# A change to a kernel

A Trainium2 kernel in Tile. Each change is traced through the code before it is run; then its result is given, and at the end why.

## The inputs

From the reference program:

~~~python
D_MODEL = 1024
BATCH = 1
SEQ = 1024
DEPTH = 2
CTX_LEN = 256
GRID_W = 64
BLOCK = 128
WINDOW = 128
ROPE_BASE = 10000.0
NORM_EPS = 1e-6
NEG_INF = -1e30
F32 = jnp.float32
MIX_W = D_MODEL
RW_HEAD = 64
RW_W = MIX_W // 4
RW_HEADS = RW_W // RW_HEAD
RW_DECAY_LORA = 32
RW_ICLR_LORA = 32
RW_GATE_LORA = 64
RW_GN_EPS = 64e-5
DF_W = MIX_W // 4
DF_HEADS = 4
DF_V = DF_W // DF_HEADS
DF_QK = DF_V // 2
GQ_W = MIX_W - RW_W - DF_W
GQ_HEAD = 64
GQ_HEADS = GQ_W // GQ_HEAD
GQ_KV = 2
GQ_GROUP = GQ_HEADS // GQ_KV
D_FF = ((8 * D_MODEL // 3 + 127) // 128) * 128
IN_SIZES = (RW_W, RW_W, RW_W, RW_GATE_LORA, 2 * RW_DECAY_LORA, 2 * RW_ICLR_LORA,
            DF_HEADS * 2 * DF_QK, DF_HEADS * 2 * DF_QK, DF_W,
            GQ_HEADS * GQ_HEAD, GQ_KV * GQ_HEAD, GQ_KV * GQ_HEAD)
IN_W = sum(IN_SIZES)
kernel_name = 'hybrid_rwkv7_diffattn_swa_prefix_dit'
_first_inputs = setup_inputs
_narrow_inputs = setup_inputs
~~~

The reference program's inputs, by name, type and shape:

~~~text
x: float32 [1, 1024, 1024]
c: float32 [1, 1024]
ctx: float32 [1, 256, 1024]
c_ctx: float32 [1024]
ada_w: float32 [2, 1024, 6144]
ada_b: float32 [2, 6144]
norm_g: float32 [2, 4, 1024]
w_in: float32 [2, 1024, 2496]
w_out: float32 [2, 1024, 1024]
rw_conv: float32 [2, 3, 768]
rw_w0: float32 [2, 2, 256]
rw_w_up: float32 [2, 2, 32, 256]
rw_a0: float32 [2, 2, 256]
rw_a_up: float32 [2, 2, 32, 256]
rw_g_up: float32 [2, 64, 256]
rw_k_k: float32 [2, 256]
rw_k_a: float32 [2, 256]
rw_r_k: float32 [2, 4, 64]
rw_ln_g: float32 [2, 256]
rw_ln_b: float32 [2, 256]
df_lambda: float32 [2, 4, 32]
df_norm_g: float32 [2, 64]
gq_sink: float32 [2, 8]
ff_w_gate: float32 [2, 1024, 2816]
ff_w_up: float32 [2, 1024, 2816]
ff_w_down: float32 [2, 2816, 1024]
ff_conv_w: float32 [2, 3, 2816]
ff_conv_b: float32 [2, 2816]
~~~

## The kernel

This version passes the check below. Parts that the changes do not touch are left out, as marked.

~~~python
import math
from contextlib import ExitStack
import numpy as np
import concourse.bass as bass
import concourse.tile as tile
from concourse import mybir
from concourse._compat import with_exitstack
F32 = mybir.dt.float32
F32R = mybir.dt.float32r
BF16 = mybir.dt.bfloat16
I32 = mybir.dt.int32
AF = mybir.ActivationFunctionType
ALU = mybir.AluOpType
AX = mybir.AxisListType
PSUM = bass.MemoryType.PSUM
DRAM = bass.MemoryType.DRAM
D = 1024
T = 1280
NT = 10
NCTX = 2
KD = 8
DFF = 2816
NF = DFF // 128
NEPS = 1e-6
GEPS = 64e-5
CDEC = -0.5 * math.exp(-0.5)
NEG = -1e30
SEGS = ((0, 256), (256, 1024))
DEPTH = 2
IB = 1
QR = 'sync'
QA = 'sync'
QN = 'sync'
QI = 'gpsimd'
SA = (6, 4)
SB = (7, 7)
LAG = 2
VT = ((), (1,3))
YB = 2
QB = 1
PKB = 12
SHARE = 1.0
AHD = (0.3, 0.3)
AHG = (0.05, 0.05)
LEAD = (2, 2)
GQL = (2, 2)
ADS = (4, 4)
HPG = (0, 0)
HPA = (0, 0)
ABF = 8
NLO = "vp"
QF = "sync"
OPX = (1, 3, 5, 7)
VHB = 1
QSB = 3
PTB = 3
GPB = 4
TL = True
BASE = ("hA0", "fB", "x", "xj", "h")
DLD = (1, 1)
OPB = 1, 3, 3
ED = "p"
EX = "v"
EY = "v"
EZ = "p"
ES = "p"
EM = "v"
# ... lines 68 to 71 left out
HB = 2
MRB = "od"
UFB = "ds"
ODB = 1
XB = 2
RRB = 2
PCP = ()
GRAM = 2
ADB = 0
HPO = (4000, 1000)
INV = ('pvp', 'vpp')
RSP = ""
GXB = 2
GDL = (4, 4)
GHI = "v"
GLO = "p"
RT = "x", "x", "dr", "dh", "dl"
NX = 2
FA = 2
RB = 3
UB = 2
DF_HEADS = 4
DF_SCALE = 32 ** -0.5
LN2 = math.log(2.0)
GQ_SCALE = 64 ** -0.5
# ... lines 97 to 113 left out
    same = (t[:, None] // 64) == (t[None, :] // 64)
# ... lines 115 to 136 left out
    for nm, dim in (("df", 32), ("gq", 64)):
# ... lines 138 to 147 left out
class K:
    def __init__(self, ctx, tc, a, out, stop=None):
        self.ctx, self.tc, self.nc, self.a, self.out = ctx, tc, tc.nc, a, out
        self.stop = stop
        ec = ctx.enter_context
        self.cp = ec(tc.tile_pool(name="const", bufs=1))
        self.dp = ec(tc.tile_pool(name="dram", bufs=1, space=DRAM))
        self.sp = ec(tc.tile_pool(name="small", bufs=1))
        self.uid = 0
        self.rs = None
        self.banks, self.pools, self.mp = {}, {}, None
    def nm(self, p):
        self.uid += 1
        return f"{p}{self.uid}"
    def sbuf(self, name, tags=(), side="left"):
        es = ExitStack()
        p = es.enter_context(self.tc.tile_pool(name=name, bufs=1, reuse_waits="tile", side=side))
        for t in tags:
            self.pools[t] = p
            es.callback(self.pools.pop, t)
        if not tags:
            self.mp = p
        return es
    def psum(self, name, banks, side="left"):
        es = ExitStack()
        self.pp = p = es.enter_context(self.tc.tile_pool(name=name, bufs=1, space=PSUM, reuse_waits="tile", side=side))
        for n, (t, k) in banks.items():
            self.banks[n] = (p, t, k)
            es.callback(self.banks.pop, n, None)
        return es
    def al(self, tag, shape, bufs=1, dt=F32, n=None):
        return self.pools.get(tag, self.mp).tile(shape, dt, tag=tag, bufs=bufs, name=self.nm(n or tag))
    def sm(self, shape, tag, bufs=2, dt=F32):
        return self.sp.tile(shape, dt, tag=tag, bufs=bufs, name=self.nm(tag))
    def bk(self, n):
        pool, tag, bufs = self.banks[n if n in self.banks else None]
        return pool.tile([128, 512], F32, tag=tag, bufs=bufs, name=self.nm(n))
    def dram(self, shape, n):
        return self.dp.tile(shape, F32, name=n, tag=n)
    def load(self, out, in_, q=None):
        (q or self.nc.sync).dma_start(out=out, in_=in_)
    def rsqrt(self, y, ss, scale, eps, n, op1=ALU.add, tag="n"):
        v = self.nc.vector
        p = ss.shape[0]
# ... lines 192 to 198 left out
        for _ in range(3):
# ... lines 200 to 208 left out
    def split(self, hi, lo, src, eh, el):
        nc = self.nc
        if eh == "a":
            nc.scalar.activation(hi, src, AF.Copy)
        elif eh == "v":
            nc.vector.tensor_copy(hi, src)
        else:
            nc.gpsimd.tensor_copy(hi, src)
        e = nc.vector if el == "v" else nc.gpsimd
        e.tensor_tensor(out=lo, in0=src, in1=hi, op=ALU.subtract)
    def mm3(self, out, lh, ll, rh, rl, first, last):
        mm = self.nc.tensor.matmul
        mm(out, lh, rh, start=first, stop=False)
        mm(out, lh, rl, start=False, stop=False)
        mm(out, ll, rh, start=False, stop=last)
    def consts(self):
        nc, a = self.nc, self.a
        self.ident = self.cp.tile([128, 128], F32, name="ident", tag="ident")
# ... lines 227 to 238 left out
        self.scr_n = self.dram([3, 128 * 1024], "scr_n")
# ... lines 240 to 243 left out
        nc.scalar.activation(t, r, AF.Tanh, scale=0.5)
        nc.vector.tensor_scalar(out=t, in0=t, scalar1=1.0, scalar2=0.5, op0=ALU.add, op1=ALU.mult)
        nc.vector.tensor_tensor(out=t, in0=t, in1=r, op=ALU.mult)
        ps = self.bk("c")
        nc.tensor.transpose(ps[:, :16], t, self.ident[:16, :16])
        self.sT = self.cp.tile([128, 8, 2], F32, name="sT", tag="sT")
# ... lines 250 to 278 left out
    def ada_first(self):
# ... lines 280 to 304 left out
        A = self.sm([128, 2, 8], "modA", 2)
# ... lines 306 to 308 left out
    def modT(self, l, part):
# ... lines 310 to 315 left out
        ps = self.bk("modT")
# ... lines 317 to 319 left out
        A = self.sm([128, 2, 8], "modA", 2)
# ... lines 321 to 335 left out
        ps = self.bk("par")
# ... lines 337 to 359 left out
    def rw_consts2(self, l):
        nc, a = self.nc, self.a
        c = lambda n, sh, dt=F32: self.al(n, sh, 1, dt)
        self.Rb = [c(f"R{j}", [128, 4, 128]) for j in range(2)]
        for t in self.Rb:
            nc.gpsimd.memset(t, 0.0)
        self.lnp = c("lnp", [128, 2, 256])
        self.load(self.lnp[:, 0], a["rw_ln_g"][l].partition_broadcast(128))
        self.load(self.lnp[:, 1], a["rw_ln_b"][l].partition_broadcast(128))
        self.gup = c("gup", [64, 256])
        self.load(self.gup, a["rw_g_up"][l])
# ... lines 371 to 390 left out
    def mask(self, tag, r):
        m = self.al(tag, [128, 4])
        self.load(m[r:r + 8], self.a["k_mask8"])
        return m
    def gq_consts(self):
        self.mask8 = self.mask("mask8", 64)
        self.identr = self.al("identr", [128, 128], 1, F32R)
        self.nc.vector.tensor_copy(self.identr, self.ident)
        self.band3 = None
    def xsrc(self, i, t):
        if i < 0:
            if t < NCTX:
                return self.a["ctx"][0, t * 128:(t + 1) * 128, :]
            return self.a["x"][0, (t - NCTX) * 128:(t - NCTX + 1) * 128, :]
        return self.scr_x[i][t * 128:(t + 1) * 128, :]
    def norm_hT(self, *args, **kw):
        K.together(self.norm_steps(*args, **kw))
    def norm_rows(self, src, tiles):
# ... lines 409 to 426 left out
        return xs
    def norm_steps(self, src, tiles, A, SH, dst, one=None, hb=HB):
        nc = self.nc
        n = len(tiles)
# ... lines 431 to 443 left out
    GROUPS = (((2, 3, 4), (0, 1)), ((5, 6, 7), (8, 9)))
    def load_hT(self, *args):
        h = []
        K.together(self.load_steps(h, *args))
        return h
    def load_steps(self, h, src, g, half, A, SH):
        tiles = self.GROUPS[g][half]
        n = 128 * len(tiles)
        w = n
        h += [self.al("hB" if half else f"hA{g}", [128, 2, w], 8, F32R) for _ in range(KD)]
        yield from self.norm_steps(src, tiles, A, SH, lambda k: (h[k][:, 0], h[k][:, 1]))
    def wchunk(self, l, cols):
        out = []
        w2 = lambda k: (self.al("wr", [128, 512], 3), self.al("w", [128, 512], 22, F32R, "wh"),
                        self.al("w", [128, 512], 22, F32R, "wl"))
        K.together(self.wsteps(out, l, cols, w2))
        return out
    def wsteps(self, out, l, cols, slots):
        for k in range(KD):
            r, hi, lo = slots(k)
            w = 0
            for c0, n in cols:
                self.load(r[:, w:w + n], self.a["w_in"][l, k * 128:(k + 1) * 128, c0:c0 + n])
                w += n
            self.split(hi[:, :w], lo[:, :w], r[:, :w], "a", "v" if k % 2 else "p")
            out.append((hi, lo))
            yield
    def fm_proj(self, W, o, m, evac, g, halves):
        for i in halves:
            t0, n = self.GROUPS[g][i][0] * 128, len(self.GROUPS[g][i]) * 128
            ps = self.bk("fm")
            for k in range(KD):
                (wh, wl), h = W[k], self.h[i][k]
                self.mm3(ps[:m, :n], wh[:, o:o + m], wl[:, o:o + m], h[:, 0], h[:, 1], k == 0, k == KD - 1)
            evac(ps[:m, :n], slice(t0, t0 + n))
    def rw_proj(self, W, o, j, g, halves):
        def evac(ps, tok):
            st = self.al("stg", [128, 384], 4)[:, :tok.stop - tok.start]
            self.nc.scalar.activation(st, ps, AF.Copy)
            self.load(self.scr_raw[j][:, tok], st)
        self.fm_proj(W, o, 128, evac, g, halves)
    def rw_lora(self, W, o_gd, o_wd, g, halves):
        nc = self.nc
        def egd(ps, tok):
            st = self.al("stg", [128, 384], 4)[:64, :tok.stop - tok.start]
            nc.scalar.activation(st, ps, AF.Tanh, scale=0.5)
            nc.gpsimd.tensor_scalar(out=st, in0=st, scalar1=1.0, scalar2=0.5, op0=ALU.add, op1=ALU.mult)
            self.load(self.scr_sg[:, tok], st)
        def ewa(ps, tok):
            st = self.al("stg", [128, 384], 4)[:, :tok.stop - tok.start]
            nc.scalar.activation(st[0:64], ps[0:64], AF.Tanh)
            nc.vector.tensor_copy(st[64:128], ps[64:128])
            self.load(self.scr_wa[:, tok], st)
        self.fm_proj(W, o_wd, 128, ewa, g, (1, 0))
        self.fm_proj(W, o_gd, 64, egd, g, halves)
    def tm_proj(self, W, i, j, w):
        ps = self.bk("tm")
        c = slice(j * 128, j * 128 + 128)
        for k in range(KD):
            self.mm3(ps[:, :w], self.h[i][k][:, 0, c], self.h[i][k][:, 1, c], W[k][0][:, :w], W[k][1][:, :w], k == 0, k == KD - 1)
        return ps
    def rope(self, dst, ps, tab, g, dim):
        nc = self.nc
        hf = dim // 4
# ... lines 508 to 519 left out
        nc.gpsimd.tensor_tensor(out=dst, in0=t1[:, :w], in1=t2[:, :w], op=ALU.add)
    def parts(self, x, src, n, w, d, scale=1.0):
        nc = self.nc
        xv = x[:, :2 * w].rearrange("p (n s d) -> p n s d", n=n, s=2)
        sv = src.rearrange("p (n d) -> p n d", n=n)
        if scale != 1.0:
            nc.vector.tensor_scalar(out=sv, in0=sv, scalar1=scale, scalar2=None, op0=ALU.mult)
        nc.scalar.activation(xv[:, :, 0], sv, AF.Copy)
        nc.gpsimd.tensor_tensor(out=xv[:, :, 1], in0=sv, in1=xv[:, :, 0], op=ALU.subtract)
# ... lines 529 to 542 left out
    ATTN = ((0, [(960, 512)]), (512, [(1472, 256), (2240, 256)]), (1024, [(1728, 512)]))
    def attn_proj(self, l, g, W0=None, done=None):
# ... lines 545 to 547 left out
        for base, cols in self.ATTN:
            W = W0 if W0 and base == 0 else self.wchunk(l, cols)
            for i, j, t in [(i, j, t) for i in range(2) for j, t in enumerate(self.GROUPS[g][i])]:
# ... lines 551 to 564 left out
                elif base == 512:
                    nc.scalar.activation(o, ps, AF.Copy)
                    if not ctx:
                        self.rope(o[:, 256:384], ps[:, 256:384], self.rope_gq[:, t - NCTX], 2, 64)
# ... lines 569 to 571 left out
                else:
                    if ctx:
                        nc.scalar.activation(o, ps, AF.Copy)
                    else:
                        self.rope(o, ps, self.rope_gq[:, t - NCTX], 8, 64)
                    self.parts(x, o, 8, 512, 64)
                def store(base=base, t=t, x=x, tok=tok):
                    if base == 0:
                        st = self.stacks(x, 8).rearrange("p (a h) t -> p a h t", a=2)
                        for i in range(2):
                            for m in range(2):
                                dst = self.scr_df[i, :, m, :, tok].rearrange("h p t -> p h t")
                                self.load(dst[32 - 32 * i:96 - 32 * i], st[64 * m:64 * m + 64, i])
                                self.load(dst[64 * i:64 * i + 32], st[64 * m:64 * m + 32, i])
                    elif base == 512:
                        st = self.stacks(x[:, 0:256], 2)
                        dst = self.scr_gk[:, :, tok].rearrange("g p t -> p g t")
                        self.load(dst[0:64], st[0:64, 0:2])
                        self.load(dst[64:192], st[:, 0:2])
                    else:
                        self.load(self.scr_gq[t], self.stacks(x, 8))
# ... lines 593 to 599 left out
    def in_rwkv(self, l, g):
        last = l == DEPTH - 1
        hv = (0,) if last and g == 0 else (1, 0)
        W = self.wchunk(l, [(512, 448)])
        self.rw_lora(W, 256, 320, g, hv)
        self.rw_proj(W, 0, 4, g, (1, 0))
        self.rw_proj(W, 128, 5, g, (1, 0))
        W = self.wchunk(l, [(0, 512)])
        for j, h in ((0, hv), (2, (1, 0)), (1, hv), (3, (1, 0))):
            self.rw_proj(W, j * 128, j, g, h)
    def in_start(self, l, src):
        self.mod = self.modT(l, 0) if l else self.ada_first()
        self.h = [[]]
        self.W0 = []
        yield from self.load_steps(self.h[0], src, 0, 0, *self.mod)
    def in_weights(self, l):
        pair = []
        def slots(k):
            hi = self.al("fB", [128, 512], 8, F32R)
            if k > 5:
                lo = self.al("fraw", [128, 512], 2, F32R)
            else:
                if k % 2 == 0:
                    pair[:] = [self.al("fwh", [128, 2, 512], 3, F32R)]
                lo = pair[0][:, k % 2]
            return self.al("cv", [128, 512], 2), hi, lo
        yield from self.wsteps(self.W0, l, self.ATTN[0][1], slots)
    def in_first(self, l, src, done):
        A, SH = self.mod
# ... lines 629 to 637 left out
        for _ in self.attn_proj(l, 0, self.W0, done):
            for _ in range(4):
                next(side, None)
    def in_second(self, l, src):
        nxt = [self.load_hT(src, 1, 0, *self.mod)]
        self.in_rwkv(l, 0)
        self.h = nxt + [self.load_hT(src, 1, 1, *self.mod)]
        self.in_rwkv(l, 1)
    BATCH = ((0, 1, 2, 3), (4, 5, 6, 7, 16, 17, 18, 19), (8, 9, 10, 11, 12, 13, 14, 15))
    def rw_conv(self, ct, pr, v, last, x):
        nc = self.nc
        a = 256 * pr
        raw = self.al("raw" + x, [128, 3, 258], 1)
        j0 = 1 if last and pr == 0 else 0
        lo, hi = (a if pr < 2 else a - 1), (a + 256 if pr in (0, 4) else a + 257)
        if pr < 2:
            nc.gpsimd.memset(raw[:, :, 0:1], 0.0)
        if pr in (0, 4):
            nc.gpsimd.memset(raw[:, :, 257:258], 0.0)
        self.load(raw[:, j0:, lo - a + 1:hi - a + 1],
                  self.scr_raw[2 * j0 + ct:6:2, :, lo:hi].rearrange("j p t -> p j t"), getattr(nc, QR))
        res = []
        for i in range(3):
# ... lines 661 to 665 left out
            w = [self.pt[:, 6 * t + 2 * i + ct:6 * t + 2 * i + ct + 1] for t in range(3)]
            nc.scalar.activation(o, raw[:, i, 1:257], AF.Copy, scale=w[1])
            for t in (0, 2):
                nc.vector.scalar_tensor_tensor(out=o, in0=raw[:, i, t:t + 256], scalar=w[t], in1=o, op0=ALU.mult, op1=ALU.add)
        return res[0], res[1]
    def rw_begin(self):
        two = lambda: [[[None] * 5 for _ in range(2)] for _ in range(2)]
        return dict(v=[self.al("rv", [128, T], 2) for _ in range(2)], pq=two(), kb=two(), R=None,
                    G=[None] * 20, wa={},
                    wc=self.sm([128, 20, 2, 2], "wc", 1),
                    bon=[self.sm([128, 20], "bonus", 2) for _ in range(2)])
    def rw_prep(self, st, ct, pr, last, x=""):
        nc = self.nc
        v, wc = st["v"][ct], st["wc"]
        vv, gp, act, mm = nc.vector, nc.gpsimd, nc.scalar, nc.tensor.matmul
        pt, ph = self.pt, self.ph
        kkw, rkw = pt[:, 22 + ct:23 + ct], pt[:, 26 + ct:27 + ct]
        tmp = lambda sh, n, dt=F32: self.al("rt" + x, sh, self.RTB, dt, n)
        tm1 = lambda sh, n, dt=F32: self.al("r1" + x, sh, 3 if x else 4, dt, n)
        w0c = self.w0b.rearrange("p (d c) -> p d c", d=2)[:, :, ct * 128:ct * 128 + 128]
        w2c = self.lora[0:64].rearrange("p (d c) -> p d c", d=2)[:, :, ct * 128:ct * 128 + 128]
        c0 = pr * 256
        sl = slice(c0, c0 + 256)
        r, k = self.rw_conv(ct, pr, v, last, x)
        if ct == 0:
            st["wa"][pr] = self.al("wa", [128, 256], 2)
            self.load(st["wa"][pr], self.scr_wa[:, sl], getattr(nc, QR))
        wa = st["wa"][pr]
        sq = tm1([128, 256], "sq")
        act.activation(sq, k, AF.Square, scale=kkw)
        pk = self.bk("kn")
        for i in range(2):
# ... lines 698 to 704 left out
        vv.tensor_tensor(out=th, in0=pw.rearrange("p (i d c) -> p i d c", i=2, d=2),
                         in1=w0c.unsqueeze(1).broadcast_to([128, 2, 2, 128]), op=ALU.add)
        act.activation(th, th, AF.Tanh, scale=0.5)
        yield
        thh = tmp([128, 2, 2, 128], "thh", F32R)
        act.activation(thh, th, AF.Copy, bias=1.0)
        thl = tmp([128, 2, 2, 128], "thl", F32R)
        vv.scalar_tensor_tensor(out=thl, in0=th, scalar=1.0, in1=thh, op0=ALU.add, op1=ALU.subtract)
        rx = tm1([128, 4, 64], "rx")
        act.activation(rx, rs.unsqueeze(2).broadcast_to([128, 4, 64]), AF.Copy)
        ps = self.bk("kk")
        for i in range(2):
            nc.tensor.transpose(ps[:, i * 128:i * 128 + 128], rx[:, 2 * i:2 * i + 2].rearrange("p a b -> p (a b)"), self.ident)
        kk = tm1([128, 256], "kk")
        vv.scalar_tensor_tensor(out=kk, in0=k, scalar=kkw, in1=ps[:, :256], op0=ALU.mult, op1=ALU.mult)
# ... lines 720 to 722 left out
        for d in range(2):
            mm(pa[:, d * 256:d * 256 + 256], self.lora[64:128, d * 256 + ct * 128:d * 256 + ct * 128 + 128], wa[64:128],
               start=True, stop=True)
            act.activation(ta[:, d], pa[:, d * 256:d * 256 + 256], AF.Tanh, scale=0.5,
                           bias=ph[:, 2 * d + ct:2 * d + ct + 1])
        kb2 = k.unsqueeze(1).broadcast_to([128, 2, 256])
        kd = tmp([128, 2, 256], "kd")
        act.activation(kd, ta, AF.Identity, scale=ph[:, 4 + ct:5 + ct], bias=ph[:, 6 + ct:7 + ct])
        vv.tensor_tensor(out=kd, in0=kd, in1=kb2, op=ALU.mult)
        vv.scalar_tensor_tensor(out=ta, in0=ta, scalar=1.0, in1=kk.unsqueeze(1).broadcast_to([128, 2, 256]),
                                op0=ALU.add, op1=ALU.mult)
        yield
        for d in range(2):
# ... lines 736 to 740 left out
            ea = tmp([128, 512], "ea")
            act.activation(ea, pc, AF.Exp, scale=CDEC)
            eb = tm1([128, 256], "eb")
            act.activation(eb, pc[:, 0:256], AF.Exp, scale=-CDEC)
            if (pr, d) in ((1, 1), (4, 0)):
                slot = ("pkC", 2) if (pr, ct) == (1, 0) else ("pkD", 6)
            else:
                slot = ("pkA", 10) if pr in (0, 2) or (pr, ct) == (1, 0) else ("pkB", PKB)
            pq = self.al(slot[0], [128, 4, 128], slot[1], n="pq")
            kb = self.al(slot[0], [128, 4, 128], slot[1], n="kb")
            s0 = 4 * pr if d == 0 else (0 if pr == 0 else 20 - 4 * pr)
            if d == 0:
                f = lambda ap: ap.rearrange("p (c t) -> p c t", c=4)
                fq = f
                gp.tensor_copy(wc[:, s0:s0 + 4, ct, 0], ea[:, 63:256:64])
            else:
                f = lambda ap: ap[:, ::-1].rearrange("p (c t) -> p c t", c=4)
                fq = lambda ap: ap.rearrange("p (c t) -> p c t", c=4)[:, ::-1, :]
                gp.tensor_copy(wc[:, s0:s0 + 4, ct, 1], ea[:, 0:256:64][:, ::-1])
            gp.tensor_tensor(out=pq[:, :, 64:128], in0=f(kk), in1=f(ea[:, 256:512]), op=ALU.mult)
            vv.tensor_tensor(out=kb[:, :, 0:64], in0=f(kd[:, d]), in1=f(eb), op=ALU.mult)
            vv.tensor_tensor(out=kb[:, :, 64:128], in0=f(ta[:, d]), in1=f(eb), op=ALU.mult)
            gp.tensor_tensor(out=pq[:, :, 0:64], in0=fq(r), in1=fq(ea[:, 0:256]), op=ALU.mult)
            pi = pr if d == 0 else 4 - pr
            st["pq"][ct][d][pi], st["kb"][ct][d][pi] = pq, kb
            yield
        bs = tm1([128, 256], "bs")
        gp.tensor_tensor(out=bs, in0=kd[:, 0], in1=kd[:, 1], op=ALU.add)
        vv.scalar_tensor_tensor(out=bs, in0=bs, scalar=rkw, in1=r, op0=ALU.mult, op1=ALU.mult)
        bon = self.bk("bon")
        for i in range(2):
            mm(bon[:, 2 * i:2 * i + 2], bs[:, i * 128:i * 128 + 128], self.cols[:, 0:2], start=True, stop=True)
        vv.tensor_copy(st["bon"][ct][:, 4 * pr:4 * pr + 4], bon[:, :4])
        yield
    @staticmethod
    def chunk(d, s):
        return s if d == 0 else (16 + s if s < 4 else s - 4)
    def rw_system(self, st, ct, b, p0):
        nc = self.nc
        nv = self.scr_n[b].rearrange("(s u z i j) -> s z i u j", u=8, z=2, i=32, j=32)
        dst = self.scr_n[b].rearrange("(s d c h z i j) -> c h z i (s d) j", d=2, c=2, h=2, z=2, i=32, j=32)
        for h in range(2):
            ps = self.bk("sys")
            hp = slice(64 * h, 64 * h + 64)
            for i in range(4):
                for d in range(2):
                    c = self.chunk(d, self.BATCH[b][p0 + i])
                    x = (2 * i + d) * 64
                    nc.tensor.matmul(ps[64:128, x:x + 64], st["kb"][ct][d][c // 4][hp, c % 4, 64:128],
                                     st["pq"][ct][d][c // 4][hp, c % 4, 64:128], start=True, stop=True)
            o = self.al("rt", [128, 8, 64], self.RTB, n="nm")
            nc.scalar.activation(o[64:128], ps[64:128].rearrange("p (n c) -> p n c", n=8), AF.Copy, scale=-0.5)
            for z in range(2):
                self.load(dst[ct, h, z, :, 2 * p0:2 * p0 + 8], o[64 + 32 * z:96 + 32 * z, :, 32 * z:32 * z + 32], getattr(nc, QN))
        yield
    def rw_inverse(self, b):
        nc = self.nc
        vv = nc.vector if INV[self.l][b] == "v" else nc.gpsimd
        n = len(self.BATCH[b]) * 16
        N = self.al("N", [128, 32, 32])[:n]
        self.load(N, self.scr_n[b, :n * 1024].rearrange("(p i j) -> p i j", i=32, j=32), getattr(nc, QI))
        Y = self.al("Y", [128, 32, 32])[:n]
        yf = Y.rearrange("p i j -> p (i j)")
        nc.gpsimd.memset(yf, 0.0)
        nc.gpsimd.memset(yf[:, 0:1024:33], 1.0)
        tmp = self.al("invt", [128, 256])[:n]
        yield
        for j in range(31, 0, -1):
            w = 32 - j
            o = tmp[:, 0:j * w].rearrange("p (a b) -> p a b", b=w)
            vv.tensor_tensor(out=o, in0=N[:, 0:j, j].unsqueeze(2).broadcast_to([n, j, w]),
                             in1=Y[:, j, j:32].unsqueeze(1).broadcast_to([n, j, w]), op=ALU.mult)
            vv.tensor_tensor(out=Y[:, 0:j, j:32], in0=Y[:, 0:j, j:32], in1=o, op=ALU.add)
            if j % IB == 0:
                yield
        si = self.scr_i[b, :, :n * 1024]
        self.load(si[0], yf, getattr(nc, QI))
        nc.scalar.activation(N, Y.rearrange("p i j -> p j i"), AF.Copy)
        self.load(si[1], N.rearrange("p i j -> p (i j)"), getattr(nc, QI))
    def rw_gram(self, st, s):
        nc = self.nc
        mm, vv = nc.tensor.matmul, nc.vector
        b = [i for i in range(3) if s in self.BATCH[i]][0]
        p = self.BATCH[b].index(s)
        G = st["G"][s] = self.al("G", [128, 8, 128], self.GB)
        for h in range(2):
            ps = self.bk("gram")
            hp = slice(64 * h, 64 * h + 64)
            for d in range(2):
                c = self.chunk(d, s)
                for ct in range(2):
                    x = (2 * d + ct) * 128
                    mm(ps[:, x:x + 128], st["kb"][ct][d][c // 4][hp, c % 4], st["pq"][ct][d][c // 4][hp, c % 4], start=True, stop=True)
            vv.tensor_tensor(out=G[:, h:8:2].rearrange("p (d c) t -> p d c t", d=2), in0=ps.rearrange("p (d c t) -> p d c t", d=2, c=2),
                             in1=self.gmask.unsqueeze(2).broadcast_to([128, 2, 2, 128]), op=ALU.mult)
        if p % 4 == 0:
            st["XT"] = XT = self.al("XT", [128, 32, 32], self.XTB)
            self.load(XT[64:96], self.scr_i[b, 1].rearrange("(n z i j) -> z i n j", z=2, i=32, j=32)[0][:, 8 * p:8 * p + 32], nc.scalar)
        XT = st["XT"]
        ps = self.bk("off")
        m1 = XT[96:128].rearrange("p n j -> p (n j)")[:, p % 4 * 256:p % 4 * 256 + 256]
        for u in range(8):
            mm(ps[96:128, u * 32:u * 32 + 32], G[64:96, u, 96:128], XT[64:96, p % 4 * 8 + u], start=True, stop=True)
        nc.scalar.activation(m1, ps[96:128, 0:256], AF.Copy)
        iv = self.scr_i[b, 0].rearrange("(s u z i j) -> s z i u j", u=8, z=2, i=32, j=32)
        for z in range(2):
            self.load(G[64 + 32 * z:96 + 32 * z, :, 64 + 32 * z:96 + 32 * z], iv[p, z], nc.scalar)
        for u in range(8):
            mm(ps[64:96, 256 + u * 32:288 + u * 32], m1[:, u * 32:u * 32 + 32], G[96:128, u, 96:128], start=True, stop=True)
        nc.scalar.activation(G[64:96, :, 96:128], ps[64:96, 256:512].rearrange("p (u j) -> p u j", u=8), AF.Copy)
    GB, XTB, RTB = 2, 1, 6
    def rw_kv(self, st, s):
        nc = self.nc
        kv = st["kv", s] = self.al("kv", [128, 2, 512], 2)
        cs = [self.chunk(d, s) for d in range(2)]
        x = 64 * (19 - cs[1])
        if s < 19:
            dg = self.al("dg", [128, 4, 128], 1)
            nc.gpsimd.tensor_tensor(out=dg, in0=self.ident.unsqueeze(1).broadcast_to([128, 4, 128]),
                                    in1=st["wc"][:, s].rearrange("p c d -> p (c d)").unsqueeze(2).broadcast_to([128, 4, 128]), op=ALU.mult)
        for ct in range(2):
# ... lines 862 to 864 left out
            for d in range(2):
                if s < 19:
                    nc.tensor.matmul(pb[:, d * 128:d * 128 + 128], st["kb"][ct][d][cs[d] // 4][:, cs[d] % 4], dg[:, 2 * ct + d],
                                     start=True, stop=True)
                vsrc = st["v"][ct][:, 64 * cs[0]:64 * cs[0] + 64] if d == 0 else vr
                nc.tensor.transpose(pb[0:64, 256 + d * 128:384 + d * 128], vsrc, self.ident)
            if s < 19:
                nc.scalar.activation(kv[:, ct, 0:256], pb[:, 0:256], AF.Copy, scale=self.cols[:, 2:3])
            nc.scalar.activation(kv[0:64, ct, 256:512], pb[0:64, 256:512], AF.Copy)
    def rw_step(self, st, s, last):
        nc = self.nc
        mm, vv, act = nc.tensor.matmul, nc.vector, nc.scalar
        gt, kv = st["G"][s], st["kv", s]
        cs = [self.chunk(d, s) for d in range(2)]
        R = st["R"]
        wc = st["wc"][:, s].rearrange("p c d -> p (c d)")
        CD = [(ct, d, (2 * ct + d) * 128) for ct in range(2) for d in range(2)]
        if R is not None:
            if s < 19:
                Rw = self.al("Rw", [128, 4, 64], 1)
                for h in range(2):
                    hp = slice(64 * h, 64 * h + 64)
                    nc.gpsimd.tensor_tensor(out=Rw[hp], in0=R[hp, :, 64 * h:64 * h + 64],
                                            in1=wc[hp].unsqueeze(2).broadcast_to([64, 4, 64]), op=ALU.mult)
        pv = self.bk("y")
        for ct, d, x in CD:
            for h in range(2):
                mm(pv[64:128, x + 64 * h:x + 64 * h + 64], gt[0:64, 4 * d + 2 * ct + h, 64:128],
                   kv[0:64, ct, 256 + d * 128 + h * 64:320 + d * 128 + h * 64], start=True, stop=True)
        ys = self.al("ys", [128, 512], 2)
        act.activation(ys[64:128], pv[64:128], AF.Copy)
        if R is not None:
            py = self.bk("y")
            for ct, d, x in CD:
                mm(py[:, x:x + 128], st["pq"][ct][d][cs[d] // 4][:, cs[d] % 4], R[:, x // 128], start=True, stop=True)
            vv.tensor_tensor(out=ys[64:128], in0=py[64:128], in1=ys[64:128], op=ALU.add)
            act.activation(ys[0:64], py[0:64], AF.Copy)
        yield
        px = self.bk("y")
        for ct, d, x in CD:
            for h in range(2):
                mm(px[64:128, x + 64 * h:x + 64 * h + 64], gt[64:128, 4 * d + 2 * ct + h, 64:128],
                   ys[64:128, x + 64 * h:x + 64 * h + 64], start=True, stop=True)
        vv.tensor_copy(kv[64:128, :, 256:512], px[64:128].rearrange("p (c x) -> p c x", c=2))
        yield
        if s < 19:
            pr = self.bk("y")
            for ct, d, x in CD:
                mm(pr[:, x:x + 128], kv[:, ct, d * 128:d * 128 + 128], kv[:, ct, 256 + d * 128:384 + d * 128], start=True, stop=True)
            Rn = st["R"] = self.Rb[s % len(self.Rb)]
            for h in range(2):
                hp = slice(64 * h, 64 * h + 64)
                o, i = Rn[hp, :, 64 * h:64 * h + 64], pr[hp].rearrange("p (n v) -> p n v", n=4)[:, :, 64 * h:64 * h + 64]
                if R is None:
                    vv.tensor_copy(o, i)
                else:
                    vv.tensor_tensor(out=o, in0=i, in1=Rw[hp], op=ALU.add)
            yield
        if last and s < 4:
            return
        po = self.bk("y")
        for ct, d, x in CD:
            for h in range(2):
                mm(po[0:64, x + 64 * h:x + 64 * h + 64], gt[:, 4 * d + 2 * ct + h, 0:64],
                   kv[:, ct, 256 + d * 128 + h * 64:320 + d * 128 + h * 64], start=True, stop=True)
        os = self.al("os", [64, 512], 1)
        if R is None:
            act.activation(os, po[0:64], AF.Copy)
        else:
            vv.tensor_tensor(out=os, in0=po[0:64], in1=ys[0:64], op=ALU.add)
        for d in range(2):
            nat = cs[d] if d == 0 else 19 - cs[d]
            self.load(self.scr_o[d, 64 * nat:64 * nat + 64].rearrange("p (c x) -> p c x", c=2),
                      os.rearrange("p (c d x) -> p d c x", c=2, d=2)[:, d])
        yield
    def rw_readout(self, st, tiles, tag="rt", bufs=6, end=False):
        nc = self.nc
        vv, gp, act, mm = nc.vector, nc.vector if end else nc.gpsimd, nc.scalar, nc.tensor.matmul
        tmp = lambda sh, n, dt=F32: self.al(tag, sh, bufs, dt, n)
        sl = slice(tiles[0], tiles[1] + 1, tiles[1] - tiles[0])
        sg = tmp([64, 2, 128], "sg")
        self.load(sg, self.scr_sg.rearrange("p (t c) -> p t c", c=128)[:, sl])
# ... lines 947 to 967 left out
        for ct in range(2):
            for i, t in enumerate(tiles):
                c = (2 * ct + i) * 128
                nc.tensor.transpose(pv[:, c:c + 128], st["v"][ct][:, t * 128:t * 128 + 128], self.ident)
            vv.tensor_tensor(out=bv[:, :, 2 * ct:2 * ct + 2], in0=pv[:, ct * 256:ct * 256 + 256].rearrange("p (t h v) -> p t h v", t=2, h=2),
                             in1=st["bon"][ct].rearrange("p (t h) -> p t h", h=2)[:, sl].unsqueeze(3).broadcast_to([128, 2, 2, 64]),
# ... lines 974 to 982 left out
    def sooner(self, g, offset):
        while True:
            with self.tc.high_priority(offset) if offset else ExitStack():
                x = next(g, self)
            if x is self:
                return
            yield x
    @staticmethod
    def together(*gs):
        gs = list(gs)
        while gs:
            for g in list(gs):
                if next(g, gs) is gs:
                    gs.remove(g)
    EARLY = ("rv", "cols", "gmask", "tri", "lora", "w0b", "raw", "rk", "wa", "r1", "th", "rt", "pkA", "pkC", "N", "Y", "invt")
    @staticmethod
    def beside(*gs):
        gs = list(gs)
        while gs:
            for g in list(gs):
                if next(g, gs) is gs:
                    gs.remove(g)
                else:
                    yield
    @staticmethod
    def chain(*gs):
        return (x for g in gs for x in g)
    def rw_first(self, l, last):
        self.rw_consts(l)
        st = self.st = self.rw_begin()
        prep = lambda pr, ct: self.rw_prep(st, ct, pr, last)
        yield from prep(0, 0)
        yield from prep(0, 1)
        for ct in range(2):
            yield from self.rw_system(st, ct, 0, 0)
        yield from prep(1, 0)
        yield from self.rw_inverse(0)
    def rw_rest(self, l, last):
        st = self.st
        self.rw_consts2(l)
        chain, tg = self.chain, self.together
        prep = lambda pr, ct, x="": self.rw_prep(st, ct, pr, last, x)
        system = lambda b, p0: chain(*(self.rw_system(st, ct, b, p0) for ct in range(2)))
        read = lambda *tiles, end=False: chain(*(self.rw_readout(st, t, *(("pkB", PKB, True) if end else ())) for t in tiles))
        ahead = chain(prep(4, 0), prep(1, 1), prep(4, 1), system(1, 0), system(1, 4),
# ... lines 1028 to 1053 left out
    DF_TAGS = ("ks", "qs", "p", "vh", "dy", "dsq", "doT", "mask8d", "fold", "dnm", "dL", "dmn", "dtot", "dnl", "lni", "lne", "dss", "drs", "ms",
               "aw", "am", "ab")
    def cast(self, out, in_):
        self.nc.gpsimd.dma_start(out=out, in_=in_)
    def ones(self, k, r):
        self.nc.gpsimd.memset(k[r:r + 8].bitcast(F32), 1.0)
    def max_rows(self, q, r, nm, n, mask, bank="mT"):
        nc = self.nc
        ms = self.al("ms", [128, 8], 3, F32R)
        if n < 4:
            nc.gpsimd.memset(ms.bitcast(F32), 0.0)
        nc.vector.tensor_copy(ms[:, 0:n], nm)
        nc.vector.tensor_tensor(out=ms[:, 4:4 + n], in0=nm, in1=ms[:, 0:n], op=ALU.subtract)
        ps = self.bk(bank)
        nc.tensor.matmul(ps[r:r + 8, 0:128], ms.bitcast(F32), self.ident, start=True, stop=True)
        nc.vector.tensor_tensor(out=q[r:r + 8].rearrange("p (b t) -> p b t", b=n),
                                in0=ps[r:r + 8, 0:128].unsqueeze(1).broadcast_to([8, n, 128]),
                                in1=mask[r:r + 8, 0:n].unsqueeze(2).broadcast_to([8, n, 128]), op=ALU.mult)
    def unflip(self, o, n, d, tag, bank="yT"):
        nc = self.nc
        s = self.al(tag, [65, 512], 1, n="oT")[:d]
        nc.scalar.activation(s[:, :n * 128], o[0:d, :n * 128], AF.Copy)
        ps = self.bk(bank)
        for i in range(n):
            nc.tensor.transpose(ps[:, i * d:i * d + d], s[:, i * 128:i * 128 + 128], self.ident[0:d, 0:d])
        return ps[:, :n * d].rearrange("p (t d) -> p t d", t=n)
    DELAY = 3
# ... lines 1081 to 1102 left out
    def blend(*gs):
        gs = [[0.0, i, t, g] for i, (g, t) in enumerate(gs)]
        while gs:
            x = min(gs)
            c = next(x[3], None)
            if c is None:
                gs.remove(x)
            else:
                x[0] += c / x[2]
    @staticmethod
    def limit(g, cost):
        while cost > 0:
            c = next(g, None)
            if c is None:
                return
            cost -= c
            yield c
    @staticmethod
    def flush(late, n):
        while len(late) > n:
            late.pop(0)()
    def neg_log(self, y, L, n):
        v = self.nc.vector
        it = self.al("lni", [128, 8], 2, I32)[:, :n]
        e = self.al("lne", [128, 8], 2)[:, :n]
        v.tensor_copy(y, L.bitcast(I32))
        v.tensor_scalar(out=y, in0=y, scalar1=-LN2 / (1 << 23), scalar2=LN2 * (127 - 0.043), op0=ALU.mult, op1=ALU.add)
        for _ in range(3):
            self.nc.scalar.activation(e, y, AF.Exp)
            v.tensor_tensor(out=e, in0=e, in1=L, op=ALU.mult)
            v.scalar_tensor_tensor(out=y, in0=y, scalar=1.0, in1=e, op0=ALU.add, op1=ALU.subtract)
    def df_units(self, l, late):
        nc = self.nc
        vv, act, gp, mm = nc.vector, nc.scalar, nc.gpsimd, nc.tensor.matmul
# ... lines 1137 to 1139 left out
        for hd in range(DF_HEADS):
            hs = {}
            def head(hd=hd, hs=hs):
                self.flush(late, 0)
                k = self.al("ks", [128, 2, T], 1, F32R)
                self.cast(k[0:96], self.scr_df[1, hd].rearrange("m r t -> r m t"))
                self.ones(k, 96)
                hs["K"] = [k[:, m] for m in range(2)]
                hs["v"] = self.al("vh", [128, NT, 64], VHB)
                self.load(hs["v"], self.scr_v[hd].rearrange("(t p) d -> p t d", p=128))
            def finish(o, t0, nt, hd=hd):
                y = self.al("dy", [128, 4, 64], 1)[:, :nt]
                vv.tensor_copy(y, o)
                sq = self.al("dsq", [128, 4, 64], 1)[:, :nt]
                gp.tensor_tensor(out=sq, in0=y, in1=y, op=ALU.mult)
                ss, rs = self.al("dss", [128, 4], 2)[:, :nt], self.al("drs", [128, 4], 2)[:, :nt]
                vv.tensor_reduce(out=ss, in_=sq, axis=AX.X, op=ALU.add)
                self.rsqrt(rs, ss, 1.0 / 64, NEPS, nt, tag="d")
                gp.tensor_tensor(out=sq, in0=y, in1=rs.unsqueeze(2).broadcast_to([128, nt, 64]), op=ALU.mult)
                gp.tensor_tensor(out=sq, in0=sq, in1=self.dng.unsqueeze(1).broadcast_to([128, nt, 64]), op=ALU.mult)
                self.load(self.scr_y[t0 * 128:(t0 + nt) * 128, 256 + hd * 64:320 + hd * 64].rearrange("(t p) d -> p t d", p=128), sq)
            for gi, (t0, nt) in enumerate(groups):
                nk = 2 if t0 < NCTX else NT
                us = {}
                def scores(t0=t0, nt=nt, nk=nk, us=us, hs=hs, first=gi == 0, head=head, hd=hd):
# ... lines 1165 to 1173 left out
                    K2 = hs["K"]
                    def chunk(c, m, i, s):
                        act.activation(s, s, AF.Exp, bias=nm[:, c, m, i:i + 1],
                                       accum_out=L[:, c, m, i:i + 1])
# ... lines 1178 to 1217 left out
                def values(t0=t0, nt=nt, nk=nk, us=us, hs=hs, finish=finish):
# ... lines 1219 to 1222 left out
                    def result():
                        s = self.al("doT", [128, 512], 1)[:, :w]
                        act.activation(s, o[:, :w], AF.Copy)
                        u = self.bk(UFB)
                        for i in range(nt):
                            mm(u[:, i * 64:i * 64 + 64], s[:, i * 128:i * 128 + 128], self.fold, start=True, stop=True)
                        finish(u[:, :nt * 64].rearrange("p (t d) -> p t d", t=nt), t0, nt)
                    for j in range(nk):
# ... lines 1231 to 1240 left out
                        pair.append((j, p))
                        def product(pair=tuple(pair)):
                            for j, p in pair:
                                r = 64 * (j % 2)
                                mm(o[r:r + 64, :w], v[:, j], p[:, 0, :w], start=j < 2, stop=j >= nk - 2)
                            if j == nk - 1:
                                result()
# ... lines 1248 to 1255 left out
    def gq_units(self, l, late):
        nc = self.nc
        vv, act, gp, mm = nc.vector, nc.scalar, nc.gpsimd, nc.tensor.matmul
        t1 = 2 if l == DEPTH - 1 else 0
        units = []
        H = [{}, {}]
        for qt, g in ((qt, g) for qt in range(t1, NT) for g in range(2)):
# ... lines 1263 to 1282 left out
            def scores(g=g, qt=qt, kts=kts, us=us, hs=hs, head=head):
                if qt == t1:
                    head()
                KH, KL = hs["K"]
# ... lines 1287 to 1296 left out
                def prod(o, h, k0, n):
                    hc = slice(h * 128, h * 128 + 128)
                    for i0, i1 in ((k0, min(k0 + n, 6)), (max(k0, 6), k0 + n)):
                        if i0 < i1:
                            c, x = slice((i0 % 6) * 128, (i0 % 6 + i1 - i0) * 128), slice((i0 - k0) * 128, (i1 - k0) * 128)
                            mm(o[:, x], q1[:, hc], KH[i0 // 6][:, c], start=True, stop=False)
                            mm(o[:, x], q2[0:64, hc], KL[i0 // 6][0:64, c], start=False, stop=True)
# ... lines 1304 to 1323 left out
            def values(g=g, qt=qt, kts=kts, us=us, hs=hs):
                KH, KL = hs["K"]
                q1, q2 = us["q1"], us["q2"]
                o = self.bk("o")
                def result():
                    es = self.al("ges", [128, 4], 2)
                    vv.scalar_tensor_tensor(out=es, in0=us["nm"], scalar=GQ_SCALE, in1=self.sink[:, 4 * g:4 * g + 4], op0=ALU.mult, op1=ALU.add)
                    act.activation(es, es, AF.Exp)
                    u = self.unflip(o, 4, 65, "xj")
                    vv.tensor_tensor(out=es, in0=u[:, :, 64], in1=es, op=ALU.add)
                    vv.reciprocal(out=es, in_=es)
                    y = self.al("gy", [128, 4, 64], 1)
                    vv.tensor_tensor(out=y, in0=u[:, :, 0:64], in1=es.unsqueeze(2).broadcast_to([128, 4, 64]), op=ALU.mult)
                    self.load(self.scr_y[qt * 128:qt * 128 + 128, 512 + g * 256:768 + g * 256], y.rearrange("p h d -> p (h d)"))
# ... lines 1338 to 1351 left out
                    def product(i=i, kt=kt, p=p):
                        v = hs["v"][kt]
                        mm(o[0:65], v[:, 0:65], p[:, 1], start=i == 0, stop=False)
                        mm(o[0:64], v[:, 65:129], p[:, 1], start=False, stop=False)
                        mm(o[0:65], v[:, 0:65], p[:, 0], start=False, stop=i == len(kts) - 1)
                        if i == len(kts) - 1:
                            result()
# ... lines 1359 to 1376 left out
    def op_weights(self, l):
# ... lines 1378 to 1380 left out
        for i, t in enumerate(slots):
# ... lines 1382 to 1392 left out
            yield
    def outproj(self, l, src, dst, A2):
        nc = self.nc
        last = l == DEPTH - 1
# ... lines 1397 to 1399 left out
        self.rs, sums = self.sm([128, NT], "rows", 2), self.sm([128, 2, NT], "rsum", 1)
        def rows(t0, t1):
            nc.vector.tensor_tensor(out=sums[:, 0, t0:t1], in0=sums[:, 0, t0:t1], in1=sums[:, 1, t0:t1], op=ALU.add)
            self.rsqrt(self.rs[:, t0:t1], sums[:, 0, t0:t1], 1.0 / D, NEPS, t1 - t0)
# ... lines 1404 to 1418 left out
        tiles = list(range(NCTX if last else 0, NT))
# ... lines 1420 to 1433 left out
            def end(t=t, o=o, gate=gate, x=x, junk="xj" if t == NT - 1 else "fu"):
                self.post(o, self.sm([128, 4], "oss", 3), self.sm([128, 1], "ors", 3), gate, x,
                          self.scr_x[dst][t * 128:t * 128 + 128, :], junk)
                for h in range(2):
                    nc.scalar.activation(self.al(junk, [128, 512], UB if junk == "fu" else 1, BF16), x[:, h * 512:h * 512 + 512], AF.Square, accum_out=sums[:, h, t:t + 1])
# ... lines 1439 to 1449 left out
        def finish():
            end()
            rows(rest, NT)
        return blk, finish
    FFN = (
# ... lines 1455 to 1463 left out
    def ffn_blocks(self, g):
        n = self.FFN[self.l][g][0]
        return {b: [self.al(t, [128, 2, n], 8, F32R, "h" + b) for _ in range(4)]
                for b, t in (("11", "hA0"), ("21", "hA0"), ("22", "fB"), ("T3", "fB"))}
    def ffn_first(self, src, A, SH):
        n, subs, zeros, halo, nb = self.FFN[self.l][0]
        blk = self.ffn_blocks(0)
        for half, z in zeros:
            for b in ("22", "T3") if half else ("11", "21"):
                for t in blk[b]:
                    self.nc.gpsimd.memset(t[:, :, z:z + 1].bitcast(F32), 0.0)
        self.edge = self.sm([128, KD], "edge", 1)
        subs += ((nb,), ((*halo, 0, 1),)),
        return blk, [(ts[0], ts[-1] + 1, self.ffn_part(src, ts, segs, A, SH, blk)) for ts, segs in subs]
    def ffn_rows(self, src, tiles, r=128, slots=None):
        xs = []
        for t in tiles:
            x = (self.al("x", [128, D], self.xb) if slots is None else self.al(slots, [128, D], 3, n="x"))[:r]
            self.load(x, self.xsrc(src, t)[:r])
            self.nc.vector.tensor_scalar(out=x, in0=x, scalar1=self.rs[:r, t:t + 1], scalar2=None, op0=ALU.mult)
            xs.append(x)
        return xs
# ... lines 1486 to 1501 left out
                    def put(name):
                        o = blk[name][kk]
                        self.split(o[:, 0, c0:c0 + w], o[:, 1, c0:c0 + w], h, "v", "p")
# ... lines 1505 to 1516 left out
        n, subs, zeros, halo, _ = self.FFN[self.l][1]
# ... lines 1518 to 1575 left out
    PROD = dict(P1=("11", "11"), P2=("12", "21"), P3=("S4", "22"), P4=("22", "T4"), P5=("S1", "T1"), P6=("S2", "T2"), P7=("S3", "T3"))
    ORDER = ("P1", "P2", "P6", "P3", "P7", "P4", "P5")
    FIRST = ("P1", "P2", "P3", "P7", "P6", "P4", "P5")
    LAST = ("P6", "P5", "P4", "P1", "P2", "P3", "P7")
    def ffn(self, l, src, A, SH, dst, nxt, before):
        nc, a = self.nc, self.a
        vv, act, gp, mm = nc.vector, nc.scalar, nc.gpsimd, nc.tensor.matmul
        last = l == DEPTH - 1
        nm = self.nm
# ... lines 1585 to 1588 left out
        W = 2 * n
# ... lines 1590 to 1594 left out
        for g in range(2):
# ... lines 1596 to 1600 left out
            def steps(f, order):
# ... lines 1602 to 1606 left out
                def blocks(names, p):
                    for i, b in enumerate(names):
                        wt[b] = [x[:, 4 * i:4 * i + 4] for x in p]
# ... lines 1610 to 1629 left out
                P = {}
                def add(o, x, y, op=ALU.add):
                    vv.tensor_tensor(out=o, in0=x, in1=y, op=op)
# ... lines 1633 to 1695 left out
            def up_gate(f):
                K.together(steps(f, self.ORDER))
            def load_down(f):
                r = ft([128, D], "dr", 1)
                self.load(r, a["ff_w_down"][l, f * 128:f * 128 + 128, :])
                hi, lo = ft([128, D], "dh", 2, F32R), ft([128, D], "dl", 2, F32R)
                self.split(hi, lo, r, "a", ED)
                wd[f] = (hi, lo)
# ... lines 1704 to 1729 left out
                def square(i, j):
                    act.activation(ft([128, D], "xj", 1, BF16), ys[i], AF.Square, accum_out=sums[:, j, i:i + 1])
# ... lines 1732 to 1868 left out
ARGS = ["x", "c", "ctx", "c_ctx", "ada_w", "ada_b", "norm_g", "w_in", "w_out", "rw_conv", "rw_w0", "rw_w_up",
        "rw_a0", "rw_a_up", "rw_g_up", "rw_k_k", "rw_k_a", "rw_r_k", "rw_ln_g", "rw_ln_b", "df_lambda",
        "df_norm_g", "gq_sink", "ff_w_gate", "ff_w_up", "ff_w_down", "ff_conv_w", "ff_conv_b"]
CONSTS = ["k_ident", "k_gmask", "k_tri", "k_cols", "k_band", "k_mask8", "k_rope_df", "k_rope_gq"]
@with_exitstack
def kernel_body(ctx: ExitStack, tc: tile.TileContext, *args):
    names = ARGS + CONSTS
    K(ctx, tc, dict(zip(names, args)), args[-1]).run()
def kernel(**inputs):
# ... lines 1878 to 1882 left out
    hc = host_consts()
    arrays, args = {}, []
    for name in ARGS + CONSTS:
        arr = np.ascontiguousarray(np.asarray(inputs[name] if name in ARGS else hc[name]))
        arrays[f"in_{name}_dram"] = arr
        args.append(nc.dram_tensor(f"in_{name}_dram", arr.shape, _mybir.dt.from_np(arr.dtype), kind="ExternalInput").ap())
    args.append(nc.dram_tensor("out_0_dram", (1, 1024, 1024), F32, kind="ExternalOutput").ap())
# ... lines 1890 to 1894 left out
~~~

## The check

Each version is built for the chip and then run in the instruction-level simulator with its race detector on. The run must end, and the outputs must be finite and agree with the reference within bounds. A version can fail by a data race, a semaphore race, a deadlock, NaN or inf, wrong values, a read of memory that it has not written, or a refusal by the build. The simulator fills memory that was never written with NaN and refuses most reads of bytes that still belong to an earlier tile. Tile gives a tile its slot at its first write; tiles of one tag take their slots in the order in which the code first writes them, while other ready work may be reordered; a deadlock over slots is found when the kernel is built.

## Change 1, to the kernel above

~~~diff
--- before.py
+++ after.py
@@ -777,21 +777,21 @@
         return s if d == 0 else (16 + s if s < 4 else s - 4)
     def rw_system(self, st, ct, b, p0):
         nc = self.nc
-        nv = self.scr_n[b].rearrange("(s u z i j) -> s z i u j", u=8, z=2, i=32, j=32)
-        dst = self.scr_n[b].rearrange("(s d c h z i j) -> c h z i (s d) j", d=2, c=2, h=2, z=2, i=32, j=32)
+        dst = self.scr_n[b].rearrange("(s d c h z i j) -> c d z i h s j", d=2, c=2, h=2, z=2, i=32, j=32)
         for h in range(2):
             ps = self.bk("sys")
             hp = slice(64 * h, 64 * h + 64)
             for i in range(4):
                 for d in range(2):
                     c = self.chunk(d, self.BATCH[b][p0 + i])
-                    x = (2 * i + d) * 64
-                    nc.tensor.matmul(ps[64:128, x:x + 64], st["kb"][ct][d][c // 4][hp, c % 4, 64:128],
+                    nc.tensor.matmul(ps[64 * d:64 * d + 64, 64 * i:64 * i + 64], st["kb"][ct][d][c // 4][hp, c % 4, 64:128],
                                      st["pq"][ct][d][c // 4][hp, c % 4, 64:128], start=True, stop=True)
-            o = self.al("rt", [128, 8, 64], self.RTB, n="nm")
-            nc.scalar.activation(o[64:128], ps[64:128].rearrange("p (n c) -> p n c", n=8), AF.Copy, scale=-0.5)
-            for z in range(2):
-                self.load(dst[ct, h, z, :, 2 * p0:2 * p0 + 8], o[64 + 32 * z:96 + 32 * z, :, 32 * z:32 * z + 32], getattr(nc, QN))
+            o = self.al("rt", [128, 4, 64], self.RTB, n="nm")
+            nc.scalar.activation(o, ps[:, :256].rearrange("p (n c) -> p n c", n=4), AF.Copy, scale=-0.5)
+            for d in range(2):
+                for z in range(2):
+                    r = 64 * d + 32 * z
+                    self.load(dst[ct, d, z, :, h, p0:p0 + 4], o[r:r + 32, :, 32 * z:32 * z + 32], getattr(nc, QN))
         yield
     def rw_inverse(self, b):
         nc = self.nc
@@ -823,14 +823,15 @@
         b = [i for i in range(3) if s in self.BATCH[i]][0]
         p = self.BATCH[b].index(s)
         G = st["G"][s] = self.al("G", [128, 8, 128], self.GB)
-        for h in range(2):
-            ps = self.bk("gram")
-            hp = slice(64 * h, 64 * h + 64)
-            for d in range(2):
-                c = self.chunk(d, s)
-                for ct in range(2):
-                    x = (2 * d + ct) * 128
-                    mm(ps[:, x:x + 128], st["kb"][ct][d][c // 4][hp, c % 4], st["pq"][ct][d][c // 4][hp, c % 4], start=True, stop=True)
+        pair = [self.bk("gram") for _ in range(2)]
+        for d in range(2):
+            c = self.chunk(d, s)
+            for ct in range(2):
+                x = (2 * d + ct) * 128
+                for h in range(2):
+                    hp = slice(64 * h, 64 * h + 64)
+                    mm(pair[h][:, x:x + 128], st["kb"][ct][d][c // 4][hp, c % 4], st["pq"][ct][d][c // 4][hp, c % 4], start=True, stop=True)
+        for h, ps in enumerate(pair):
             vv.tensor_tensor(out=G[:, h:8:2].rearrange("p (d c) t -> p d c t", d=2), in0=ps.rearrange("p (d c t) -> p d c t", d=2, c=2),
                              in1=self.gmask.unsqueeze(2).broadcast_to([128, 2, 2, 128]), op=ALU.mult)
         if p % 4 == 0:
@@ -910,7 +911,9 @@
         if s < 19:
             pr = self.bk("y")
             for ct, d, x in CD:
-                mm(pr[:, x:x + 128], kv[:, ct, d * 128:d * 128 + 128], kv[:, ct, 256 + d * 128:384 + d * 128], start=True, stop=True)
+                for h in range(2):
+                    hc = slice(d * 128 + 64 * h, d * 128 + 64 * h + 64)
+                    mm(pr[64 * h:64 * h + 64, x + 64 * h:x + 64 * h + 64], kv[:, ct, hc], kv[:, ct, 256 + hc.start:256 + hc.stop], start=True, stop=True)
             Rn = st["R"] = self.Rb[s % len(self.Rb)]
             for h in range(2):
                 hp = slice(64 * h, 64 * h + 64)
~~~

### Trace

1. Hunks in order.
- `rw_system`: drops the unused `nv`; re-views `scr_n[b]` as `c d z i h s j`; matmul outputs move to `ps[64*d:64*d+64, 64*i:64*i+64]` in bank "sys"; `o` (tag "rt") becomes [128,4,64]; four stores per `h` instead of two.
- `rw_gram`: two "gram" PSUM tiles are taken together as `pair`; the `h` loop moves innermost; both evacuations into `G` follow all eight matmuls.
- `rw_step`: each 128×128 matmul into `pr` (bank "y") becomes two matmuls of 64×64 output on the diagonal blocks.

2. `rw_system`, DRAM addresses. The flat order `(s d c h z i j)` is unchanged, so s has size 128·1024/(2·2·2·2·1024) = 8. Strides in elements: j 1, i 32, z 1024, h 2048, c 4096, d 8192, s 16384.
- Old store: `dst[ct, h, z, :, 2*p0:2*p0+8]` covered (s d) = 2·p0+n with n = 2i+d, so s = p0+i and direction d.
- New store: `dst[ct, d, z, :, h, p0:p0+4]` has shape [32, 4, 32] = (row, s, j). The source `o[r:r+32, :, 32z:32z+32]` is [32, 4, 32], with block n = loop `i`, so s = p0+i.
- First trip: b=0, p0=0, ct=0, h=0, d=0, z=0 gives offset 0, s 0..3. Middle: ct=1, h=0, d=1, z=0, p0=0 gives 8192+4096 = 12288. Last: p0=4, ct=1, h=1, d=1, z=1 gives s=7 at 114688+8192+4096+2048+1024 = 130048, ending at 131072, the row's size.
- For b=0, `rw_inverse` reads n = 64 blocks of 1024, that is s 0..3, all written by p0=0 over both ct. The written set equals the old one, and the four stores of one `h` differ in (d, z), so none overlap.

3. `rw_system`, values. The matmul has lhsT `kb[hp, c%4, 64:128]` [64,64] and rhs `pq[hp, c%4, 64:128]` [64,64], giving [64,64] on partitions 64d..64d+63, columns 64i..64i+63. Row r = 64d+32z, columns 32z..32z+31 is diagonal block z of direction d: r = 0, 32, 64, 96. This is the block the old code took at 64+32z. The copy reads `ps[:, :256]`: i 0..3 cover columns 0..255 and d 0..1 cover partitions 0..127, so every element read was written in this tile. Each matmul has `start=True, stop=True`. The Trainium skill, "PSUM — Partial Sum Buffer", states that such a matmul clears the written-bits and not the data, so earlier blocks survive and nothing accumulates. `o` shrinks from 2 KiB to 1 KiB per partition; `ea` [128,512] keeps the "rt" slot at 2 KiB.

4. `rw_system`, bank conflict? Within one `h`, all eight matmuls read operands from `hp`, one row tile, and alternate between column tiles 0 and 64 of one bank. The same PSUM page permits different column tiles in one bank on disjoint partitions and forbids it only for different row tiles. Tile positions are (0,0), (0,64) for h=0 and (64,0), (64,64) for h=1, each matching the operand and output start partitions at multiples of 32. The h=1 matmuls use a fresh tile from `self.bk("sys")`, allocated inside the `h` loop. The stores are plain fp32 copies on the sync queue, with a contiguous last dim of 32 elements and partitions from dim 0. This hunk closes.

5. `rw_gram`, values. Trip d=0, ct=0: x=0, into `pair[0][:, 0:128]` from partitions 0..63 and `pair[1][:, 0:128]` from 64..127. Trip d=0, ct=1: x=128. Last, d=1, ct=1: x=384, ending at 512. Each tile gets four blocks covering [128,512], with the operands of the old loop. `enumerate(pair)` gives h and `ps` in matching order for `G[:, h:8:2]`. After the loop `ps` is rebound by `ps = self.bk("off")` before its next use.

6. `rw_gram`, row tiles. Consecutive matmuls now alternate between row tiles 0 and 64. They write `pair[0]` and `pair[1]`, two different tiles: these occupy separate banks, or the second takes the slot only after the `tensor_tensor` has read the first. Within one tile the row tile never changes. The line `mm(pair[h]...` ties each tile to one row tile and closes the conflict.

7. `rw_gram`, slots. Could two live "gram" tiles deadlock? `bk` takes tag and `bufs` from `self.banks["gram"]`, or from `self.banks[None]` where the name is absent. That table is filled by `psum`, called from `run`, which is left out.
- With one slot: the second matmul in code order writes `pair[1]` and needs the slot of `pair[0]`, which frees only after its read; that read needs three more matmuls into `pair[0]`, but none of these depends on `pair[1]`, so Tile can reorder them ahead of it. The old code ran with one slot; the new order likely can too.
- With two or more slots: `pair[0]` takes one, `pair[1]` the other. `rw_gram` has no `yield`, so no other tile of the tag is first written between them in code order. Earlier holders must release without depending on this gram.
- Evidence in print: the constant `RRB = 2`, whose use is not among the printed lines. It agrees with two slots without proving it.
- Shared tag with "y"? In `rw_step`, `pv`, `py`, `px` and `pr` have all their readers written before the next `yield`, so none is held across an interleaved `rw_gram`. The "off" tile is written after both reads of `pair`, and waits only on those.
No printed line gives a cycle.

8. `rw_step`, values. The old product was `kv[:, ct, d*128:+128]`ᵀ · `kv[:, ct, 256+d*128:+128]`; element (m, n) depends on lhsT column m and rhs column n. The readers take `pr[hp]` viewed as [64,4,128] at `[:, :, 64h:64h+64]`, so rows 64h.. and columns x+64h.. for x = 0, 128, 256, 384.
- ct=0, d=0, h=0: hc = 0:64, rhs 256:320, out `pr[0:64, 0:64]`.
- ct=0, d=1, h=1: x=128, hc = 192:256, rhs 448:512, out `pr[64:128, 192:256]`.
- ct=1, d=1, h=1: x=384, out `pr[64:128, 448:512]`.
These are exactly the diagonal blocks of the old result. Off-diagonal blocks are now unwritten; the only readers are the `tensor_copy` and `tensor_tensor` through `i`, whose pattern skips them. No unwritten byte is read.

9. `rw_step`, inputs and banks. `kv[:, ct, 0:256]` comes from `rw_kv` when s < 19, `kv[0:64, ct, 256:512]` from `rw_kv`, and `kv[64:128, :, 256:512]` from the `px` copy just above; the guard `if s < 19` matches. All eight matmuls contract over 128 partitions, row position 0, with column tiles 0 and 64 on disjoint partitions. Their neighbours on TensorE, the `px` and `po` matmuls, use other tiles from `self.bk("y")`, with evacuations ordered by Tile. No waits were removed, as no reader or writer of a tile disappeared.

10. Weighing. Steps 2 to 4, 5 to 6 and 8 to 9 show the same values at the same addresses, no unwritten read, and no two row tiles in one live bank. The riskiest new access is the first write of `pair[1]` while `pair[0]` is unfinished; `RRB = 2` is the printed support for two slots, and the read of `pair[0]` does not depend on `pair[1]`. Next comes the partly written `pr`, closed by the slice `[:, :, 64 * h:64 * h + 64]`. The forecast is that the version passes.

Verdict before the run: it passes the check (chance of passing: 80 in 100).

### Result

The version passed the check. It also gave the right result on a Trainium2 chip.

## Why change 1 passed

A near version failed with a data race:

~~~text
PsumBankConflict: PSUM bank conflict (core 0): PE WRITE(sys760_3705) and the earlier PE WRITE(sys760_3705) both use PSUM bank 0, partitions 0-31, and nothing orders them: the earlier instruction is PE instruction #1802 and engine PE is only synchronized with PE instructions through #1763. PSUM collision: two Tensor Engine matmuls from different row tiles (stationary operands at SBUF partitions 0 and 64, tiling mode 64x64) write the same PSUM bank quadrant (partitions 0-63 and 0-63) without ordering. The PE array runs different row tiles of one tiling mode concurrently; on trn2 this is NRT error 1004 (PSUM_COLLISION) at 4 or more fp32 columns per matmul and silently wrong sums at 1-2 columns. [cut]
~~~

From that version to this one:

~~~diff
--- before.py
+++ after.py
@@ -779,20 +779,18 @@
         nc = self.nc
         dst = self.scr_n[b].rearrange("(s d c h z i j) -> c d z i h s j", d=2, c=2, h=2, z=2, i=32, j=32)
-        ps = self.bk("sys")
         for h in range(2):
+            ps = self.bk("sys")
             hp = slice(64 * h, 64 * h + 64)
             for i in range(4):
-                x = (4 * h + i) * 64
                 for d in range(2):
                     c = self.chunk(d, self.BATCH[b][p0 + i])
-                    nc.tensor.matmul(ps[64 * d:64 * d + 64, x:x + 64], st["kb"][ct][d][c // 4][hp, c % 4, 64:128],
+                    nc.tensor.matmul(ps[64 * d:64 * d + 64, 64 * i:64 * i + 64], st["kb"][ct][d][c // 4][hp, c % 4, 64:128],
                                      st["pq"][ct][d][c // 4][hp, c % 4, 64:128], start=True, stop=True)
-        o = self.al("rt", [128, 2, 4, 64], self.RTB, n="nm")
-        nc.scalar.activation(o.rearrange("p h n c -> p (h n c)"), ps, AF.Copy, scale=-0.5)
-        for d in range(2):
-            for z in range(2):
-                r = 64 * d + 32 * z
-                for h in range(2):
-                    self.load(dst[ct, d, z, :, h, p0:p0 + 4], o[r:r + 32, h, :, 32 * z:32 * z + 32], getattr(nc, QN))
+            o = self.al("rt", [128, 4, 64], self.RTB, n="nm")
+            nc.scalar.activation(o, ps[:, :256].rearrange("p (n c) -> p n c", n=4), AF.Copy, scale=-0.5)
+            for d in range(2):
+                for z in range(2):
+                    r = 64 * d + 32 * z
+                    self.load(dst[ct, d, z, :, h, p0:p0 + 4], o[r:r + 32, :, 32 * z:32 * z + 32], getattr(nc, QN))
         yield
     def rw_inverse(self, b):
~~~

The rule comes from the Trainium skill, "PSUM — Partial Sum Buffer": different column tiles may write one bank together, different row tiles may not, and software must separate them. The message states the row-tile half of it.

In `rw_system`, `hp` sets the row tile (operand partitions 0 or 64) and `d` sets the column tile (`ps[64 * d:64 * d + 64, ...]`). The line that protects it is `ps = self.bk("sys")` inside `for h in range(2)`, where the starting kernel also had it. Each tile then receives eight matmuls from one row tile. The h=1 tile lands in another bank, or reuses the slot after the `activation` has read the h=0 tile; the slot count is not printed.

The near version took `ps` once, above the loop, and separated the heads only by `x = (4 * h + i) * 64`: columns 0..255 and 256..511 of one bank. The message names `sys760_3705` twice, stationary operands at partitions 0 and 64, and outputs on partitions 0-63: an h=0 and an h=1 matmul with d=0. It does not give `i`. At 64 columns per matmul the message predicts error 1004; no chip run of that version is shown.

`rw_gram` alternates row tiles on every matmul and holds because `pair[h]` gives each its own tile.

The trace in hindsight. No step's conclusion is found false; one clause of step 7 is too narrow. Step 4 decided it: it tied `hp` to the row tile and named the `self.bk("sys")` inside the `h` loop, the line the near version moved. It did not say how a fresh tile separates the writes (another bank, or slot reuse after the `activation`). Step 6 applied the same rule to `pair`.

Step 7 rested on left-out lines: the "gram" slot count was inferred from `RRB = 2`, and "waits only on those" for the "off" tile assumed an unseen bank table. That clause also left out `XT`: the first "off" matmuls read `XT[64:96, ...]`, so they wait on its load from `scr_i` as well. The passing build settles that doubt: no slot deadlock arises with the two `pair` tiles. The exact count stays unprinted.

To carry over. When matmuls are repacked into PSUM tiles, list the operand start partition and the output partitions of every matmul into each tile. Matmuls from different row tiles of one tiling mode onto the same partitions of one bank need separate tiles or an ordering between them; disjoint columns of one bank do not separate them.
